# A change to a kernel

A Trainium2 kernel in raw Bass. Each change is traced through the code before it is run; then its result is given, and at the end why.

## The inputs

From the reference program:

~~~python
D_MODEL = 1024
BATCH = 1
SEQ = 1024
DEPTH = 1
GRID_W = 64
CTX_LEN = 256
EPS = 1e-6
MLA_HEADS = 4
MLA_Q_LORA = 256
MLA_KV_LORA = 128
MLA_NOPE = 128
MLA_ROPE = 64
MLA_V = 128
MLA_WIDTH = MLA_HEADS * MLA_V
ROPE_BASE = 10000.0
ATTN_BLOCK = 128
HG_HEADS = 4
HG_K = 128
HG_V = 64
HG_WIDTH = HG_HEADS * HG_V
HG_CHUNK = 64
FN_GROUPS = 4
FN_GROUP_DIM = 64
FN_WIDTH = FN_GROUPS * FN_GROUP_DIM
MIX_WIDTH = MLA_WIDTH + HG_WIDTH + FN_WIDTH
FFN_HIDDEN = -(-8 * D_MODEL // (3 * 256)) * 256
O_CQ = 0
O_CKV = O_CQ + MLA_Q_LORA
O_KR = O_CKV + MLA_KV_LORA
O_HQ = O_KR + MLA_ROPE
O_HFF = O_HQ + HG_HEADS * HG_K
O_HFB = O_HFF + HG_HEADS * HG_K
O_HI = O_HFB + HG_HEADS * HG_K
O_HG = O_HI + HG_WIDTH
O_FN = O_HG + HG_WIDTH
IN_WIDTH = O_FN + FN_WIDTH
HEAD_DIM = 64
MIX_WIDTH_2 = D_MODEL
ATTN_HEADS = 6
ATTN_KV_HEADS = 2
ATTN_GROUP = ATTN_HEADS // ATTN_KV_HEADS
ATTN_WIDTH = ATTN_HEADS * HEAD_DIM
ATTN_KV_WIDTH = ATTN_KV_HEADS * HEAD_DIM
WINDOW = 128
BLOCK_Q = 128
def setup_inputs(seed=0):
    out = dict(first_inputs(seed))
    for name, value in second_inputs(seed + 1).items():
        if name != "x":
            out[name + "_2"] = value
    return out
def setup_inputs(seed=0):
    import zlib
    import numpy as np
    out = dict(_drawn_inputs(seed))
    spreads = {}
    factors = {'ctx': 4.06,
     'norm1_g': 5.566,
     'norm2_g': 3.125,
     'q_norm_g': 8.0,
     'kv_norm_g': 8.0,
     'hg_norm_g': 8.0,
     'attn_q_norm_2': 6.173,
     'attn_k_norm_2': 5.729,
     'attn_sinks_2': 59.68,
     'rwkv_k_k_2': 73.348,
     'rwkv_ln_b_2': 33.71,
     'mem_norm_g_2': 6.994,
     'mem_q_norm_2': 8.0,
     'mem_k_norm_2': 8.0,
     'conv_b_2': 11.948,
     'rel_bias_2': 4.845,
     'rwkv_w2_2': 8.0,
     'rwkv_a2_2': 3.13,
     'rwkv_k_a_2': 4.911,
     'rwkv_ln_w_2': 6.316,
     'ffn_norm_g_2': 2.743}
    for name, (base, spread) in spreads.items():
        noise = np.random.default_rng([zlib.crc32(name.encode()), seed]).standard_normal(out[name].shape)
        drawn = base * np.exp(spread * noise) if base else spread * noise
        out[name] = __import__('jax').numpy.asarray(drawn.astype(out[name].dtype))
    for name, factor in factors.items():
        out[name] = (out[name] * factor).astype(out[name].dtype)
    return out
~~~

## The kernel

This version passes the check below. Parts that the changes do not touch are left out, as marked.

~~~python
import math
from contextlib import ExitStack
import concourse.bass as bass
from concourse import mybir
F32 = mybir.dt.float32
F32R = mybir.dt.float32r
COLS = 53184
U8 = mybir.dt.uint8
I32 = mybir.dt.int32
ALU = mybir.AluOpType
ACT = mybir.ActivationFunctionType
AX = mybir.AxisListType.X
T = 1024
TC = 256
TT = T + TC
SLOT = 2048
NSLOT = 3
VECS = {}
def vec_layout(names):
    at = 0
    for name, n in names:
        VECS[name] = (at, n)
# ... lines 23 to 29 stand in the diff
]
NVEC = vec_layout(VEC_NAMES)
NVEC8 = -(-NVEC // 8) * 8
class Plan:
    def __init__(self):
# ... lines 35 to 47 left out
    def at(self, key):
        return self.sem, self.counts.get(key, 0) if self.plan.counting else self.counts[key]
# ... lines 50 to 54 left out
    def wait_ge(self, sem, count):
        if self.seen.get(id(sem), 0) < count:
            self.seen[id(sem)] = count
            self.eng.wait_ge(sem, count)
# ... lines 59 to 80 left out
def emit(nc, D, ctx):
# ... lines 82 to 84 left out
    def rounded(at, n=1):
# ... lines 86 to 89 left out
    ps = ctx.enter_context(nc.psum_tensor("ps", [128, 4096], F32))
    def cols(a, n):
        return ar[:, a:a + n]
    class Region:
        def __init__(self, at, end=COLS):
# ... lines 95 to 100 left out
        def tile(self, n):
            return cols(self.take(n), n)
    plan = Plan()
    def sig(name, unit=1):
        return Sig(plan, ctx.enter_context(nc.semaphore(name)), unit)
    product = sig("product")
    a_evac, a_hi, a_sq, a_rstd, a_norm = sig("a_evac"), sig("a_hi"), sig("a_sq"), sig("a_rstd"), sig("a_norm")
    a_gate, a_exp, a_step = sig("a_gate"), sig("a_exp"), sig("a_step")
    v_evac, v_lo, v_norm, v_res = sig("v_evac"), sig("v_lo"), sig("v_norm"), sig("v_res")
    v_soft, v_gate, v_state, v_step = sig("v_soft"), sig("v_gate"), sig("v_state"), sig("v_step")
    evac = (a_evac, v_evac)
# ... lines 112 to 117 stand in the diff
    of_act = [a_evac, a_hi, a_sq, a_rstd, a_norm, a_gate, a_exp, a_step]
    of_dve = [v_evac, v_lo, v_norm, v_res, v_soft, v_gate, v_state, v_step]
    low = Region(0)
    vec = low.tile(NVEC)
    IDN = low.tile(128)
    ONE = low.tile(128)
    BLK = low.tile(128)
    small = low.tile(256)
    ring = [low.tile(SLOT) for _ in range(NSLOT)]
    mod = low.tile(96)
    mix0 = low.take(8192)
    mix = cols(mix0, 8192)
    H = low.at
    FT = H + 8192
    hxt = [cols(H + k * 1024, 1024) for k in range(8)]
    hx = cols(H, 8192)
    hlo = rounded(H, 8)
    mlo = rounded(mix0, 8)
    mixt = [cols(mix0 + k * 1024, 1024) for k in range(8)]
# ... lines 137 to 139 left out
    def v(name, i=0):
        return vec[:, VECS[name][0] + i:VECS[name][0] + i + 1]
    eps = v("eps")
    def mcol(part, k, c=0):
        i = 2 * (8 * part + k) + c
        return mod[:, i:i + 1]
# ... lines 146 to 149 left out
    for m in range(0, 16, 2):
        fetch(("mod", m), D["w_mod"][m // 2])
# ... lines 152 to 194 left out
    def slot(name, c=0, n=SLOT):
        return ring[fetch_at[name] % NSLOT][:, c:c + n]
    def landed(name):
        i = fetch_at[name]
        return ring_in[i % NSLOT].at(i)
    def releases(name, *by):
        freed_by[fetch_at[name]] = by
    bank_of = {}
    def bank(key, n=512):
        b = bank_of[key]
        return ps[:, b * 512:b * 512 + n]
    stage_end = {}
    r0 = Region(H + 16384)
    ohr, relb, bst = r0.tile(384), r0.tile(6), r0.tile(2304)
    WORK = H + 10240
    hc = cols(FT, 2048)
    hct = [hc[:, k * 256:(k + 1) * 256] for k in range(8)]
# ... lines 212 to 218 stand in the diff
    cq, cosb, sinb = mix[:, 4096:6144], mix[:, 6144:7168], mix[:, 7168:8192]
    cqt = [cq[:, 0:1024], cq[:, 1024:2048]]
    r1 = Region(WORK)
    ckv, kpe, rb = r1.tile(1280), r1.tile(1280), r1.tile(1280)
    vt = r1.tile(5120)
# ... lines 224 to 229 stand in the diff
    r3 = Region(WORK)
    masks = r3.tile(14 * 32).bitcast(U8)
    wide_masks = mix[:, 4096:5888].bitcast(I32)
    it = r3.tile(2560)
    O = mix[:, 6144:8192]
# ... lines 235 to 241 left out
    zg = cols(zs_at, 2048)
    St = [mix[:, 4096:4608], mix[:, 4608:5120]]
    tots = [small[:, 64:74], small[:, 74:84]]
    S0s = [small[:, 96:160], small[:, 160:224]]
# ... lines 246 to 257 left out
    acts = [cols(a, 1024) for a in act_at]
# ... lines 259 to 338 left out
    def tensor_program(pe):
# ... lines 340 to 342 left out
        def claim(key, b, *by):
            for s, k in freed.get(b, ()):
                pe.wait_ge(*s.at(k))
            freed[b] = by
            bank_of[key] = b
            return ps[:, b * 512:b * 512 + 512]
        def next_of(banks):
            banks = tuple(banks)
            turn[banks] = turn.get(banks, -1) + 1
            return banks[turn[banks] % len(banks)]
        ALL = range(8)
        def dot(o, pairs):
            for n, (lhs, rhs) in enumerate(pairs):
                ins = M.matmul(o, lhs, rhs, start=n == 0, stop=n == len(pairs) - 1)
            return ins
# ... lines 358 to 369 left out
        def sums(tag, nk, width, sq, ones, banks=ALL):
            blocks = split_blocks(width)
            held = [claim(("sum", tag, a), next_of(banks), (a_rstd, ("ln", tag, a))) for a, n in blocks]
            for k in range(nk):
                pe.wait_ge(*a_sq.at((tag, k)))
                for (a, n), o in zip(blocks, held):
# ... lines 376 to 392 stand in the diff
            for hh in range(6):
# ... lines 394 to 405 stand in the diff
                w = slot(("wi", tile // 2), 1024 * (tile % 2), 1024)
                for n_, (a, n) in enumerate(split_blocks(width)):
                    key = ("in", tile, a)
                    if of == "kr":
                        by = (a_evac, key) if a == 1024 else (v_evac, key)
                    else:
                        by = (evac[n_ % 2], key)
                    o = claim(key, next_of(ALL), by)
# ... lines 414 to 420 left out
                if tile % 2 or tile == 4:
                    releases(("wi", tile // 2), (product, key))
            sums("cq", 2, T, sq_1, ONE)
            sums("ckv", 1, TT, sq_1, ONE)
            pe.wait_ge(*landed("uq"))
            for m in range(8):
                w = slot("uq", m * 256, 256)
                for n_, (a, n) in enumerate(TB):
                    key = ("uq", m, a)
                    o = claim(key, next_of(ALL), (evac[n_] if m < 4 else v_evac, key))
# ... lines 431 to 435 left out
            releases("uq", (product, key))
            pe.wait_ge(*landed("ukv"))
            pe.wait_ge(*v_norm.at(("ckv", 0)))
            w = slot("ukv")
# ... lines 440 to 449 left out
            releases("ukv", (product, key))
        def attention():
            OT = (6, 7)
            def scores(u):
# ... lines 454 to 461 left out
                for a, n in TTB:
                    ins = dot(o[:, a:a + n], [(q1, kn[:, hh * 1280 + a:hh * 1280 + a + n]), (q2, kpe[r, a:a + n])])
                ins.then_inc(*product(("s", u)))
            def turned(u):
                pe.wait_ge(*v_soft.at(("p", u)))
                for n_, (a, n) in enumerate(TTB):
                    key = ("pt", u, a)
                    o = claim(key, next_of(OT), (evac[(u + n_) % 2], key))
# ... lines 470 to 472 left out
            def values(u):
# ... lines 474 to 477 left out
                o = claim(key, next_of(OT), (evac[u % 2], key))
                dot(o[:, 0:128], [(vt[:, c * 512 + hh * 128:c * 512 + hh * 128 + 128], Tb[u % 2][:, c * 128:c * 128 + 128])
                                  for c in range(10)]).then_inc(*product(key))
            for u in range(34):
                if u < 32:
                    scores(u)
                if 1 <= u < 33:
# ... lines 485 to 492 stand in the diff
            w = slot("hi")
            for c in range(10):
                key = ("hi", c)
                o = claim(key, next_of(ALL), (evac[c % 2], key))
                dot(o[:, 0:256], [(hsrc(k, c * 128, 128), w[:, k * 256:k * 256 + 256]) for k in range(8)]
                    ).then_inc(*product(key))
            releases("hi", (product, key))
            def inputs_of(hh):
                for part in range(3):
                    tile = 6 + 3 * hh + part
                    name = ("wi", tile // 2)
                    pe.wait_ge(*landed(name))
                    w = slot(name, 1024 * (tile % 2), 1024)
                    for n_, (a, n) in enumerate(TB if part == 0 else TTB):
                        key = ("hin", hh, part, a)
                        o = claim(key, next_of(HP), (a_evac if part == 0 else evac[(part + 1 + n_) % 2], key))
                        dot(o[:, 0:n], [(w[:, k * 128:k * 128 + 128], hsrc(k, a, n)) for k in range(8)]
                            ).then_inc(*product(key))
                        if tile % 2:
                            releases(name, (product, key))
                        yield
            def gates_and_fourier():
                name = ("wi", 9)
                pe.wait_ge(*landed(name))
                for m in range(2):
                    w = slot(name, 1024 * m, 1024)
                    for a in (0, 512):
                        key = ("hg", m, a)
                        o = claim(key, next_of(HP), (a_evac, key))
                        dot(o, [(w[:, k * 128:k * 128 + 128], hsrc(k, a, 512)) for k in range(8)]).then_inc(*product(key))
                        yield
                releases(name, (product, key))
                pe.wait_ge(*landed("fn"))
                w = slot("fn")
# ... lines 527 to 593 left out
        def readout_and_fourier():
# ... lines 595 to 604 left out
            pe.wait_ge(*table_in.at("wf"))
            for j in range(2):
                pe.wait_ge(*tile_in[j].at(("dft", j)))
# ... lines 608 to 682 left out
        def second_inputs():
# ... lines 684 to 703 left out
            for c in range(8):
# ... lines 705 to 711 left out
                dot(o[:, 0:128], pr).then_inc(*product(key))
            head_sums(("head", 5), 1, 1024)
            sums("mem", 8, 256, sq_6, ONE)
            pe.wait_ge(*landed("mk"))
# ... lines 716 to 724 left out
            pe.wait_ge(*landed("mv"))
# ... lines 726 to 736 left out
        def windows():
            OT = (6, 7)
            def scores(u):
# ... lines 740 to 743 left out
                o3 = ps[:, b * 512:b * 512 + nh * 256].rearrange("p (h j) -> p h j", h=nh)
# ... lines 745 to 804 left out
        def rwkv():
            BP, BF = range(4), range(4, 8)
            pe.wait_ge(*table_in.at("rst"))
            pe.wait_ge(*a_step.at("lora"))
            def prepare(p):
# ... lines 810 to 817 left out
                pe.wait_ge(*a_step.at(("k2", p)))
# ... lines 819 to 999 left out
    def scalar_program(act):
        A = act.eng
        def split(name):
            n = split_at[name]
            i, c, w_ = split_of[n]
            act.wait_ge(*ring_in[i % NSLOT].at(i))
# ... lines 1006 to 1020 left out
                act.wait_ge(*a_rstd.at(("ln", tag, a)))
                A.activation(dst[:, a:a + n], dst[:, a:a + n], ACT.Exp, scale=-0.5).then_inc(*a_rstd(("rs", tag, a)))
        def tile_roots(tag, nk, width, dst, scale, e):
            roots(tag, width, dst, scale, e, lambda a: ("sums", tag, nk - 1))
        def copy(key, out, in_):
# ... lines 1026 to 1033 stand in the diff
                act.wait_ge(*tile_in[k].at(("x", k)))
                squares("x", k, hxt[k], 1024, sq_0)
            tile_roots("x", 8, 1024, rx, 1.0 / 1024, eps)
            act.wait_ge(*table_in.at("ctx"))
            for k in range(8):
# ... lines 1039 to 1046 left out
            act.wait_ge(*skew_out.at(0))
# ... lines 1048 to 1072 left out
        def attention():
            scale = 1.0 / math.sqrt(192)
            for u in range(34):
# ... lines 1076 to 1082 left out
                if u < 32:
# ... lines 1084 to 1087 left out
                    A.activation(Pb[u % 2][:, 0:TT], bank(("s", u), TT), ACT.Exp, bias=nb, scale=scale,
                                 accum_out=sm).then_inc(*a_exp(u))
# ... lines 1090 to 1092 left out
        def hgrn():
            for c in range(0, 10, 2):
                copy(("hi", c), it[:, c * 256:c * 256 + 256], bank(("hi", c), 256))
            def inputs_of(hh):
                for part in range(3):
                    for n_, (a, n) in enumerate(TB if part == 0 else TTB):
# ... lines 1099 to 1101 left out
                        if part == 0:
                            act.wait_ge(*product.at(key))
                            A.activation(qs[hh % 2][:, a:a + n], bank(key, n), ACT.Silu).then_inc(*a_evac(key))
# ... lines 1105 to 1107 left out
            def gates_and_fourier():
                for m in range(2):
                    for a in (0, 512):
# ... lines 1111 to 1113 left out
                        A.activation(zg[:, m * 1024 + a:m * 1024 + a + 512], bank(key), ACT.Silu).then_inc(*a_evac(key))
# ... lines 1115 to 1119 left out
            def direction(hh, d):
# ... lines 1121 to 1127 left out
                A.activation(t1b, z, ACT.Abs).then_inc(*a_step())
                act.wait_ge(*a_step.last())
                A.activation(t1b, t1b, ACT.Exp, scale=-1.0).then_inc(*a_step())
                act.wait_ge(*a_step.last())
                A.activation(t1b, t1b, ACT.Ln, bias=v("one")).then_inc(*a_step(("ln", hh, d)))
# ... lines 1133 to 1159 left out
        def readout_and_fourier():
            act.wait_ge(*v_state.at(("o", 3)))
            A.activation(sqo, O, ACT.Square).then_inc(*a_step("sqo"))
            act.wait_ge(*v_step.at("ms"))
            A.activation(ms, ms, ACT.Ln, bias=eps, scale=1.0 / 64).then_inc(*a_step())
            act.wait_ge(*a_step.last())
            A.activation(ms, ms, ACT.Exp, scale=-0.5).then_inc(*a_step("ms"))
# ... lines 1167 to 1194 left out
        def up_1():
            for m in range(22):
# ... lines 1197 to 1199 left out
                for a in (0, 512):
                    key = ("gu", 1, m, 0, a)
                    act.wait_ge(*product.at(key))
                    A.activation(acts[m][:, a:a + 512], bank(key), ACT.Silu).then_inc(*a_evac(key))
        def up_2():
            for m in range(22):
                for half, x in ((0, stage), (1, acts[m])):
# ... lines 1207 to 1216 left out
                    if half == 0:
                        act.wait_ge(*v_evac.at(name))
                        A.activation(x, x, ACT.Silu).then_inc(*a_step(("silu", m)))
# ... lines 1220 to 1235 left out
        def second_inputs():
# ... lines 1237 to 1271 left out
            act.wait_ge(*table_in.at("mem"))
# ... lines 1273 to 1284 left out
        def windows():
            for u in range(18):
# ... lines 1287 to 1295 left out
                if u < 16:
                    nh, x, n, rows = shape(u)
                    o3 = bank(("w", u), nh * 256).rearrange("p (h j) -> p h j", h=nh)[:, :, 256 - n:256]
# ... lines 1299 to 1303 left out
                    for hh in range(nh):
                        ins = A.activation(pb[:, hh, :], pb[:, hh, :] if u < 8 else o3[:, hh, :], ACT.Exp,
                                           bias=sl[:, 8 + hh:9 + hh], scale=1.0 if u < 8 else 0.125,
                                           accum_out=sl[:, 16 + hh:17 + hh])
# ... lines 1308 to 1310 left out
                if u >= 2 and u % 2 == 0:
                    w = u - 2
                    nh, x, n, rows = shape(w)
                    m0 = 0 if w < 8 else 6144
# ... lines 1315 to 1326 left out
        def rwkv():
            A.activation(lora[0:32, :], lora[0:32, :], ACT.Tanh).then_inc(*a_step())
            A.activation(lora[64:128, :], lora[64:128, :], ACT.Sigmoid).then_inc(*a_step("lora"))
            def prepare(p):
# ... lines 1331 to 1341 left out
                A.activation(e1, k, ACT.Square, scale=v("kk", p)).then_inc(*a_step(("k2", p)))
                yield
                act.wait_ge(*v_evac.at(("k2", p, 512)))
                A.activation(e2, e2, ACT.Sqrt).then_inc(*a_step(("root", p)))
# ... lines 1346 to 1423 left out
    def vector_program(dve):
        V = dve.eng
# ... lines 1426 to 1435 left out
            V.tensor_tensor(lo_, x, hi.bitcast(F32), ALU.subtract).then_inc(*v_lo((tag, k)))
        def copy(key, out, in_):
            dve.wait_ge(*product.at(key))
            V.tensor_copy(out, in_).then_inc(*v_evac(key))
        def normed(key, x, r, gain, *tags):
# ... lines 1441 to 1459 stand in the diff
            V.scalar_tensor_tensor(gx, sc1[:, 0, :], 1.0, g1v, ALU.add, ALU.mult).then_inc(*v_step())
            V.scalar_tensor_tensor(gc, sc1[:, 1, :], 1.0, g1v, ALU.add, ALU.mult).then_inc(*v_step())
            dve.wait_ge(*v_step.last())
            for k in range(8):
                normed(("x", k), hxt[k], rx, gx[:, k:k + 1], ("rs", "x", 0), ("rs", "x", 512))
            for k in range(8):
                normed(("ctx", k), hct[k], rc, gc[:, k:k + 1], ("rs", "ctx", 0))
            dve.wait_ge(*skew_out.at(0))
# ... lines 1468 to 1470 left out
        def rope_second(key, dst, o, tmp, a, n, done):
# ... lines 1472 to 1474 left out
            V.tensor_tensor(dst[:, a:a + n], dst[:, a:a + n], tmp[:, a:a + n], ALU.add).then_inc(*v_step(done))
        def mla_inputs():
# ... lines 1477 to 1479 left out
            dve.wait_ge(*table_in.at("rope"))
# ... lines 1481 to 1484 left out
            for k in range(2):
                normed(("cq", k), cqt[k], rb[:, 0:1024], v("gq", k), ("rs", "cq", 0), ("rs", "cq", 512))
            normed(("ckv", 0), ckv, rb, v("gkv"), ("rs", "ckv", 0), ("rs", "ckv", 512), ("rs", "ckv", 1024))
# ... lines 1488 to 1503 left out
        def attention():
            scale = 1.0 / math.sqrt(192)
            for u in range(34):
# ... lines 1507 to 1520 left out
                    hh, qb = units[u - 2]
                    copy(("o", u - 2), mix[:, hh * 1024 + qb * 128:hh * 1024 + qb * 128 + 128], bank(("o", u - 2), 128))
                if u < 32:
                    dve.wait_ge(*a_exp.at(u))
# ... lines 1525 to 1532 stand in the diff
            for c in range(1, 10, 2):
                copy(("hi", c), it[:, c * 256:c * 256 + 256], bank(("hi", c), 256))
            def inputs_of(hh):
                for part in range(3):
# ... lines 1537 to 1550 left out
            def direction(hh, d):
# ... lines 1552 to 1554 left out
                dve.wait_ge(*a_step.at(("ln", hh, d)))
# ... lines 1556 to 1561 left out
                for c in range(10):
# ... lines 1563 to 1565 left out
                    ins = V.tensor_tensor_scan(bc_, ONE, gc_, 0.0, ALU.mult, ALU.add)
# ... lines 1567 to 1600 left out
                for lv in range(8):
# ... lines 1602 to 1620 left out
                    for half in range(2):
# ... lines 1622 to 1629 left out
                        else:
                            dve.wait_ge(*v_state.at(("sc", hh, d, lv - 1, half)))
                            m0 = (7 * d + lv - 1) * 128
# ... lines 1633 to 1642 left out
        def readout_and_fourier():
            o3 = O.rearrange("p (n v) -> p n v", v=64)
            dve.wait_ge(*a_step.at("sqo"))
            V.tensor_reduce(ms, sqo.rearrange("p (n v) -> p n v", v=64), AX, ALU.add).then_inc(*v_step("ms"))
            dve.wait_ge(*a_step.at("ms"))
# ... lines 1648 to 1655 left out
                    V.scalar_tensor_tensor(mix[:, 4096 + a:4096 + a + 512], bank(key), v("ghg", m), zg[:, a:a + 512],
                                           ALU.mult, ALU.mult).then_inc(*v_evac(key))
# ... lines 1658 to 1669 left out
        def residual(key, m, a, gate):
            x = hxt[m][:, a:a + 512]
            dve.wait_ge(*product.at(key))
            if gate is None:
                V.tensor_tensor(x, bank(key), x, ALU.add).then_inc(*v_res(key))
            else:
                V.scalar_tensor_tensor(x, bank(key), gate, x, ALU.mult, ALU.add).then_inc(*v_res(key))
        def out_projection(tag, gate, gain, shift):
# ... lines 1678 to 1680 left out
            for m in range(8):
                if m < 7:
                    split(("wo", tag, m + 1))
                dve.wait_ge(*tile_in[m].at(("res", tag, m)))
# ... lines 1685 to 1688 left out
            for k in range(9):
                if k < 8:
                    dve.wait_ge(*tile_out[k].at(("save", tag, k)))
# ... lines 1692 to 1705 left out
        def up_2():
            for m in range(22):
                for half, x in ((0, stage), (1, acts[m])):
# ... lines 1709 to 1715 left out
                    V.scalar_tensor_tensor(x[:, 1:1024], o[:, 0:1023], v("cw", 44 + mm), x[:, 1:1024],
                                           ALU.mult, ALU.add).then_inc(*v_step())
                    dve.wait_ge(*v_step.last())
                    V.scalar_tensor_tensor(x[:, 2:1024], o[:, 0:1022], v("cw", mm), x[:, 2:1024],
                                           ALU.mult, ALU.add).then_inc(*v_evac(name))
                dve.wait_ge(*v_evac.last())
                dve.wait_ge(*a_step.at(("silu", m)))
                V.tensor_tensor(acts[m], acts[m], stage, ALU.mult).then_inc(*v_gate(("act", 2, m)))
        def down(tag, gate):
            split(("dn", tag, 0, 0))
            for part in range(3):
# ... lines 1727 to 1729 left out
                for m in range(8):
# ... lines 1731 to 1734 left out
                    dve.wait_ge(*tile_in[m].at(("act", tag, m)))
# ... lines 1736 to 1739 left out
        def second_inputs():
# ... lines 1741 to 1744 left out
            for k in range(9):
                if k < 8:
                    dve.wait_ge(*tile_out[k].at(("x2", k)))
# ... lines 1748 to 1772 left out
        def windows():
            dve.wait_ge(*bias_in.at("sink"))
            b6 = bias.rearrange("p (h j) -> p h j", h=6)
            parts = {}
            for u in range(18):
# ... lines 1778 to 1790 left out
                if u < 16:
# ... lines 1792 to 1795 left out
                    if u < 8:
                        V.scalar_tensor_tensor(pb, s3, 0.125, b6[:, :, 256 - n:256], ALU.mult,
                                               ALU.add).then_inc(*v_soft(("b", u)))
# ... lines 1799 to 1809 left out
                if u >= 2 and u % 2:
                    w = u - 2
                    nh_, _, _, rows_ = shape(w)
                    m0 = 0 if w < 8 else 6144
# ... lines 1814 to 1816 left out
                if u < 16:
                    dve.wait_ge(*a_exp.at(("w", u)))
                    if u < 8:
                        dve.wait_ge(*a_exp.at(("sink", u)))
                        V.tensor_tensor(sm, sm, sl[:, 32:32 + nh], ALU.add).then_inc(*v_step())
# ... lines 1822 to 1826 left out
        def raws():
            V.tensor_scalar(omu, muc, -1.0, 1.0, ALU.mult, ALU.add)
            V.tensor_scalar(oka, vec[:, VECS["ka"][0]:VECS["ka"][0] + 3], -1.0, 1.0, ALU.mult,
                            ALU.add).then_inc(*v_step("mu"))
            split(("pj", 7))
            for n_, m in enumerate(raw_order):
# ... lines 1833 to 1837 left out
                V.scalar_tensor_tensor(x[:, 1:1024], bank(name, 1024)[:, 0:1023], v("mu", m), x[:, 1:1024],
                                       ALU.mult, ALU.add).then_inc(*v_evac(name))
        def rwkv():
            dve.wait_ge(*table_in.at("rst"))
            def prepare(p):
# ... lines 1843 to 1851 left out
                dve.wait_ge(*a_step.at(("root", p)))
# ... lines 1853 to 1860 left out
                V.tensor_tensor_scan(cc, rst64, sg, 0.0, ALU.mult, ALU.add).then_inc(*v_step())
                V.tensor_scalar(aa, aa, v("ka", p), oka[:, p:p + 1], ALU.mult, ALU.add).then_inc(*v_step())
# ... lines 1863 to 1875 left out
                V.tensor_tensor(fac[:, 0:15], fac[:, 0:15], c3[:, 1:16, 31], ALU.add).then_inc(*v_step(("fac", p)))
# ... lines 1877 to 1897 left out
            def group(p, j, qd):
# ... lines 1899 to 1911 left out
                V.tensor_tensor(th(TN), th(TN), bc4(IDN), ALU.add).then_inc(*v_step())
                V.tensor_tensor(th(TT_), th(AT), bc4(M_UP[1]), ALU.mult).then_inc(*v_step())
                dve.wait_ge(*v_step.last())
                V.tensor_tensor(th(TT_), th(TT_), bc4(IDN), ALU.add).then_inc(*v_step())
# ... lines 1916 to 1918 left out
                for Lv in (2, 4, 8, 16, 32):
# ... lines 1920 to 1924 left out
                    V.tensor_tensor(th(Yp), th(bank(key)), bc4(IDN), ALU.add).then_inc(*v_evac(key))
# ... lines 1926 to 1936 left out
                V.tensor_tensor(th(MT[R, c0:c0 + 512], 64), th(bank(("mt", g_))[R, :], 64),
                                bc4(IDN[:, 64 * j:64 * j + 64], R, 8, 64), ALU.add).then_inc(*v_state(("mt", g_)))
# ... lines 1939 to 1944 left out
                V.tensor_tensor(r[R, c0:c0 + 512], r[R, c0:c0 + 512], bank(("ru", g_))[R, :],
                                ALU.add).then_inc(*v_state(("ru", g_)))
            def finish(p):
# ... lines 1948 to 1951 left out
                for c in range(1, 15):
# ... lines 1953 to 1956 left out
                    V.scalar_tensor_tensor(SS[:, (c + 1) * 64:(c + 2) * 64], bank(key)[:, 0:64], fac[:, c:c + 1],
                                           NN[:, c * 64:c * 64 + 64], ALU.mult, ALU.add).then_inc(*v_state(key))
# ... lines 1959 to 1961 left out
                for n_, a in enumerate((0, 512)):
# ... lines 1963 to 1965 left out
                    V.scalar_tensor_tensor(ya, bank(key), -1.0 / 64, ya, ALU.mult, ALU.add).then_inc(*v_evac(key))
# ... lines 1967 to 1972 left out
                V.scalar_tensor_tensor(y_f, y_f, v("lnb", p), bonus, ALU.add, ALU.add).then_inc(*v_step())
# ... lines 1974 to 1992 left out
        sc2 = mod[:, 64:80].rearrange("p (m c) -> p c m", c=2)
        V.scalar_tensor_tensor(g2, sc2[:, 0, :], 1.0, vec[:, VECS["g2"][0]:VECS["g2"][0] + 8], ALU.add,
                               ALU.mult).then_inc(*v_step())
        dve.wait_ge(*v_step.last())
        out_projection(1, lambda m: mcol(2, m), lambda k: g2[:, k:k + 1], True)
# ... lines 1998 to 2004 left out
        stage_done(dve, ("dve", "raws", 0))
        rwkv()
        out_projection(2, lambda m: None, lambda k: v("ffg", k), False)
        up_2()
# ... lines 2009 to 2014 stand in the diff
        G.dma_start(relb[0:33, :], D["relb"]).then_inc(*bias_in("relb"))
        for k in range(8):
            G.dma_start(hxt[k], D["xT"][128 * k:128 * k + 128, :]).then_inc(*tile_in[k](("x", k)))
        G.dma_start(hc.rearrange("p (k t) -> p k t", k=8),
                    D["ctxT"].rearrange("(k p) t -> p k t", p=128)).then_inc(*table_in("ctx"))
        pool.wait_ge(*evac[0].at(("skew", 4)))
        pool.wait_ge(*evac[1].at(("skew", 5)))
        G.dma_start(D["skew"].rearrange("h (q m) -> q h m", m=384),
                    bst.rearrange("p (h m) -> p h m", h=6)).then_inc(*skew_out(0))
        pool.wait_ge(*table_in.at("ctx"))
        G.dma_start(cosb, D["rope"][0]).then_inc(*table_in())
        G.dma_start(sinb, D["rope"][1]).then_inc(*table_in("rope"))
        stage_over(pool, "attention", 0)
        G.dma_start(wide_masks, D["hmask"]).then_inc(*table_in("masks"))
        stage_over(pool, "hgrn", 0)
        for j in range(2):
            G.dma_start(dft[j], D["dft"][j]).then_inc(*tile_in[j](("dft", j)))
        G.dma_start(fmat, D["fmat"]).then_inc(*table_in())
        G.dma_start(wf, D["w_f"]).then_inc(*table_in("wf"))
        def block(tag, x_from, saved, last_up):
            for k in range(8):
                G.dma_start(hxt[k], x_from[128 * k:128 * k + 128, :]).then_inc(*tile_in[k](("res", tag, k)))
            for k in range(8):
                pool.wait_ge(*v_res.at(("wo", tag, k, 512)))
                G.dma_start(saved[128 * k:128 * k + 128, :], hxt[k]).then_inc(*tile_out[k](("save", tag, k)))
            pool.wait_ge(*product.at(last_up))
            for k in range(8):
                pool.wait_ge(*tile_out[k].at(("save", tag, k)))
                G.dma_start(hxt[k], saved[128 * k:128 * k + 128, :]).then_inc(*tile_in[k](("act", tag, k)))
        stage_over(pool, "mixed", 1)
        block(1, D["xT"], D["x1"], ("gu", 1, 21, 1, 512))
        for k in range(8):
            pool.wait_ge(*v_norm.at(("fin", k)))
            G.dma_start(D["x2"][128 * k:128 * k + 128, :], hxt[k]).then_inc(*tile_out[k](("x2", k)))
        pool.wait_ge(*v_lo.at(("h2", 7)))
        G.dma_start(bias.rearrange("p (h j) -> p h j", h=6),
                    D["skew"][:, 127:127 + 128 * 383].rearrange("h (q m) -> q h m", m=383)[:, :, 0:256]
                    ).then_inc(*bias_in())
        G.dma_start(sink, D["sink"]).then_inc(*bias_in("sink"))
        G.dma_start(memx.rearrange("p (k t) -> p k t", k=8),
                    D["memT"].rearrange("(k p) t -> p k t", p=128)).then_inc(*table_in("mem"))
        stage_over(pool, "raws", 0)
        G.dma_start(lw, D["lora"]).then_inc(*table_in())
        G.dma_start(rmask, D["rmask"]).then_inc(*table_in())
        G.dma_start(rst64, D["rst64"]).then_inc(*table_in("rst"))
        stage_over(pool, "rwkv", 0)
        for k in range(8):
            pool.wait_ge(*tile_out[k].at(("x2", k)))
        block(2, D["x2"], D["x3"], ("gu", 2, 21, 1))
        for i in range(4):
            pool.wait_ge(*v_res.at(("dn", 2, 2, 2 * i + 1, 512)))
            G.dma_start(D["out"][256 * i:256 * i + 256, :].rearrange("(k p) t -> p k t", p=128),
                        hx[:, 2048 * i:2048 * i + 2048].rearrange("p (k t) -> p k t", k=2)).then_inc(*out_done(i))
        pool.wait_ge(*out_done.at(3))
    def sync_program(sp):
        for i, src in enumerate(fetches):
            if i == n_before_rwkv:
                stage_over(sp, "rwkv", 0)
            if i >= NSLOT:
                for s, k in freed_by[i - NSLOT]:
                    sp.wait_ge(*s.at(k))
            sp.eng.dma_start(ring[i % NSLOT][:, 0:src.shape[1]], src).then_inc(*ring_in[i % NSLOT](i))
# ... lines 2077 to 2083 stand in the diff
        for s in signals:
            s.n = 0
        for program, engine, own in programs:
            seq = Seq(silent if plan.counting else engine)
            for s in own:
                s.by = seq
            program(seq)
def weights(np, w, cols=None):
    if cols is not None:
        w = w[:, cols]
    K, M = w.shape
    return np.ascontiguousarray(w.reshape(K // 128, 128, M // 128, 128).transpose(2, 1, 0, 3)).reshape(M // 128, 128, K)
def pairs(np, t):
    n, p, w = t.shape
    return np.ascontiguousarray(t.reshape(n // 2, 2, p, w).transpose(0, 2, 1, 3)).reshape(n // 2, p, 2 * w)
def wide(np, w):
    K, M = w.shape
    return np.ascontiguousarray(w.reshape(K // 128, 128, M).transpose(1, 0, 2)).reshape(128, K // 128 * M)
def layout(x):
    import numpy as np
    f = np.float32
    a = {k: np.asarray(t) for k, t in x.items()}
    def col(t):
        return np.ascontiguousarray(t.reshape(-1, 128).T)
    m = {}
    m["xT"] = np.ascontiguousarray(a["x"][0].T)
# ... lines 2110 to 2116 stand in the diff
        "one": np.ones((128, 1), f), "eps": np.full((128, 1), 1e-6, f), "geps": np.full((128, 1), 64e-5, f),
        "mixg": col(a["mix_norm_g_2"][0]), "memg": col(a["mem_norm_g_2"][0]),
        "aqg": np.concatenate([a["attn_q_norm_2"][0]] * 2)[:, None],
        "akg": np.concatenate([a["attn_k_norm_2"][0]] * 2)[:, None],
        "mqg": np.concatenate([a["mem_q_norm_2"][0]] * 2)[:, None],
        "mkg": np.concatenate([a["mem_k_norm_2"][0]] * 2)[:, None],
        "mu": col(a["rwkv_mu_2"][0]), "w0": col(a["rwkv_w0_2"][0]), "a0": col(a["rwkv_a0_2"][0]),
        "kk": col(a["rwkv_k_k_2"][0]), "ka": col(a["rwkv_k_a_2"][0]), "rk": col(a["rwkv_r_k_2"][0]),
        "lnw": col(a["rwkv_ln_w_2"][0]), "lnb": col(a["rwkv_ln_b_2"][0]), "ffg": col(a["ffn_norm_g_2"][0]),
        "cw": np.ascontiguousarray(a["conv_w_2"][0].reshape(3, 44, 128).transpose(2, 0, 1)).reshape(128, 132),
        "cb": col(a["conv_b_2"][0]),
    }
    m["vecs"] = np.concatenate([V[n] for n, _ in VEC_NAMES], 1)
    i = np.arange(128)
# ... lines 2131 to 2137 stand in the diff
    r = np.arange
    cols = [r(384), kr, kr, kr[swap], kr[swap], kr, kr]
    for hh in range(4):
        cols += [448 + hh * 128 + r(128), 960 + hh * 128 + r(128), 1472 + hh * 128 + r(128)]
    cols += [2240 + r(256)]
    wi = weights(np, w, np.concatenate(cols))
    wi = np.concatenate([wi, wi[:1]]) if wi.shape[0] % 2 else wi
    m["w_in"] = pairs(np, wi)
# ... lines 2146 to 2149 left out
    cols = np.concatenate([hd[k] + r(128) for k in range(4)] + pe + [p[swap] for p in pe])
    m["w_uq"] = weights(np, a["w_uq"][0], cols).transpose(1, 0, 2).reshape(128, 2048)
    cols = np.concatenate([k * 256 + r(128) for k in range(4)] + [k * 256 + 128 + r(128) for k in range(4)])
    m["w_ukv"] = a["w_ukv"][0][:, cols]
# ... lines 2154 to 2156 left out
    ang = np.concatenate([rows[:, None] * inv] * 2 + [colp[:, None] * inv] * 2, 1)
    sgn = np.where(r(64) % 32 < 16, -1, 1).astype(f)
    m["rope"] = np.stack([np.tile(np.cos(ang).T, (2, 1)), np.tile((np.sin(ang) * sgn).T, (2, 1))]).astype(f)
    hm = []
    for d in range(2):
        for lv in range(1, 8):
            Lh = 64 >> (lv - 1)
            k = (i[:, None] // (2 * Lh) == i[None] // (2 * Lh)) & (i[:, None] % (2 * Lh) < Lh) & (i[None] % (2 * Lh) >= Lh)
            hm.append(k if d == 0 else k.T)
    m["hmask"] = np.concatenate(hm, 1).astype(np.int32)
# ... lines 2167 to 2169 left out
    for fnc in (np.cos, np.sin):
        t = fnc(ph).astype(f).reshape(8, 128, 1024)[:, :, :512]
        tab.append(np.ascontiguousarray(t.transpose(1, 0, 2)).reshape(128, 4096))
# ... lines 2173 to 2184 left out
    cols = [r(384), 384 + r(64), 384 + r(64), 448 + r(64), 448 + r(64), 1920 + r(256), 640 + 1152 + r(128)]
# ... lines 2186 to 2222 left out
    D = {}
    for k, t in m.items():
        D[k] = nc.dram_tensor("in_" + k, list(t.shape), mybir.dt.from_np(t.dtype), kind="ExternalInput").ap()
    for k in ("x1", "x2", "x3"):
        D[k] = nc.dram_tensor(k, [1024, 1024], F32, kind="Internal").ap()
# ... lines 2228 to 2232 left out
~~~

## The check

Each version is built for the chip and then run in the instruction-level simulator with its race detector on. The run must end, and the outputs must be finite and agree with the reference within bounds. A version can fail by a data race, a semaphore race, a deadlock, NaN or inf, wrong values, a read of memory that it has not written, or a refusal by the build. The simulator fills memory that was never written with NaN and refuses most reads of bytes that still belong to an earlier tile.

## Change 1, to the kernel above

~~~diff
--- before.py
+++ after.py
@@ -23,7 +23,7 @@
         at += n
     return at
 VEC_NAMES = [
-    ("c", 16), ("bmod", 48), ("g1", 8), ("g2", 8), ("gq", 2), ("gkv", 1), ("ghg", 2), ("gfin", 8),
+    ("bmod", 48), ("g1", 8), ("g2", 8), ("gq", 2), ("gkv", 1), ("ghg", 2), ("gfin", 8),
     ("one", 1), ("eps", 1), ("geps", 1),
     ("mixg", 8), ("memg", 8), ("aqg", 1), ("akg", 1), ("mqg", 1), ("mkg", 1), ("mu", 10), ("w0", 3), ("a0", 3),
     ("kk", 3), ("ka", 3), ("rk", 3), ("lnw", 3), ("lnb", 3), ("ffg", 8), ("cw", 132), ("cb", 44),
@@ -112,6 +112,7 @@
     ring_in = [sig(f"ring_in{i}", 16) for i in range(NSLOT)]
     tile_in = [sig(f"tile_in{i}", 16) for i in range(8)]
     tile_out = [sig(f"tile_out{i}", 16) for i in range(8)]
+    c_in = sig("c_in", 16)
     const_in, bias_in, skew_out, table_in = sig("const_in", 16), sig("bias_in", 16), sig("skew_out", 16), sig("table_in", 16)
     out_done = sig("out_done", 16)
     of_pe = [product]
@@ -212,7 +213,6 @@
     r0 = Region(WORK)
     sq_0 = [r0.tile(1024), r0.tile(1024)]
     rx, rc = r0.tile(1024), r0.tile(256)
-    cs = small[:, 0:16]
     gx, gc, g2 = small[:, 16:24], small[:, 24:32], small[:, 32:40]
     def hsrc(k, a, n):
         return hxt[k][:, a:a + n] if a < 1024 else hct[k][:, a - 1024:a - 1024 + n]
@@ -224,6 +224,9 @@
     sq_1 = [vt[:, 0:1280], vt[:, 1280:2560]]
     qn, qpe, kn = r1.tile(4096), r1.tile(2048), r1.tile(5120)
     st = r1.tile(64)
+    c_rows = [r1.tile(1024), r1.tile(1024)]
+    c_both = cols(r1.at - 2048, 2048)
+    unused = [r1.tile(1024), r1.tile(1024)]
     Pb = [mix[:, 6144:7424], ckv]
     Tb = [rb, cq[:, 0:1280]]
     units = [(hh, qb) for hh in range(4) for qb in range(8)]
@@ -376,17 +379,6 @@
                     ins = M.matmul(o[:, 0:n], ones, sq[k % 2][:, a:a + n], start=k == 0, stop=k == nk - 1,
                                    skip_group_check=True)
                 ins.then_inc(*product(("sums", tag, k)))
-        def modulation(m0, m1, banks):
-            o = claim(("mod", m0), next_of(banks), (v_step, ("mod", m0)))
-            for m in range(m0, m1, 2):
-                pe.wait_ge(*landed(("mod", m)))
-                w = slot(("mod", m))
-                for j in range(2):
-                    c = 2 * (m + j)
-                    ins = dot(o[:, c:c + 2], [(w[:, (j * 8 + k) * 128:(j * 8 + k + 1) * 128], cs[:, 2 * k:2 * k + 2])
-                                              for k in range(8)])
-                ins.then_inc(*product(("mod", m)))
-                releases(("mod", m), (product, ("mod", m)))
         def start_and_norm():
             pe.wait_ge(*const_in.at("cst"))
             pe.wait_ge(*bias_in.at("relb"))
@@ -394,12 +386,8 @@
                 o = claim(("skew", hh), next_of(ALL), (evac[hh % 2], ("skew", hh)))
                 M.matmul(o[:, 0:384], relb[0:33, hh:hh + 1].to_broadcast([33, 128]), ohr[0:33, :],
                          start=True, stop=True).then_inc(*product(("skew", hh)))
-            pe.wait_ge(*a_step.at("cs"))
-            modulation(0, 6, ALL)
             sums("x", 8, 1024, sq_0, ONE)
-            modulation(6, 12, ALL)
             sums("ctx", 8, 256, sq_0, ONE)
-            modulation(12, 16, ALL)
         def mla_inputs():
             for tile, width, of in ((0, T, "cq"), (1, T, "cq"), (2, TT, "ckv"), (3, TT, "kr"), (4, T, "kr")):
                 pe.wait_ge(*landed(("wi", tile // 2)))
@@ -485,8 +473,6 @@
                     turned(u - 1)
                 if u >= 2:
                     values(u - 2)
-                if u % 2 == 0 and u < 32:
-                    modulation(16 + u, 18 + u, OT)
         def hgrn():
             HK, H8, HP, HO = ((0, 1), (2, 3)), ((0, 1), (2, 3)), (4, 5), (6, 7)
             pe.wait_ge(*landed("hi"))
@@ -1026,8 +1012,9 @@
             act.wait_ge(*product.at(key))
             A.activation(out, in_, ACT.Copy).then_inc(*a_evac(key))
         def start_and_norm():
+            act.wait_ge(*c_in.at("c"))
+            A.activation(c_both, c_both, ACT.Silu).then_inc(*a_step("c"))
             act.wait_ge(*const_in.at("cst"))
-            A.activation(cs, vec[:, 0:16], ACT.Silu).then_inc(*a_step("cs"))
             for hh in range(0, 6, 2):
                 copy(("skew", hh), bst[:, hh * 384:hh * 384 + 384], bank(("skew", hh), 384))
             for k in range(8):
@@ -1441,19 +1428,32 @@
             for tag in tags:
                 dve.wait_ge(*a_rstd.at(tag))
             V.scalar_tensor_tensor(x, x, gain, r, ALU.mult, ALU.mult).then_inc(*v_norm(key))
-        def modulated(m0, m1):
-            dve.wait_ge(*product.at(("mod", m1 - 2)))
-            o3 = bank(("mod", m0))[:, 2 * m0:2 * m1].rearrange("p (m c) -> p m c", c=2)
+        def modulation(m, nc_):
+            name = ("mod", m - m % 2)
+            dve.wait_ge(*landed(name))
+            w = slot(name, 1024 * (m % 2), 1024)
+            for c in range(nc_):
+                j = c if nc_ == 2 else m % 2
+                before = ("mod", m - 1, c) if nc_ == 2 or m == 17 else ("mod", m - 2, c)
+                if m > (0 if nc_ == 2 else 16):
+                    dve.wait_ge(*v_step.at(before))
+                V.scalar_tensor_tensor(unused[j], w, 1.0, c_rows[c], ALU.mult, ALU.mult,
+                                       accum_out=mod[:, 2 * m + c:2 * m + c + 1]).then_inc(*v_step(("mod", m, c)))
+            if m % 2:
+                releases(name, (v_step, ("mod", m, nc_ - 1)))
+        def biased(m0, m1, nc_):
+            m3 = mod[:, 2 * m0:2 * m1].rearrange("p (m c) -> p m c", c=2)[:, :, 0:nc_]
             bm = vec[:, VECS["bmod"][0] + m0:VECS["bmod"][0] + m1].rearrange("p (m c) -> p m c", c=1)
-            V.tensor_tensor(mod[:, 2 * m0:2 * m1].rearrange("p (m c) -> p m c", c=2), o3,
-                            bm.to_broadcast([128, m1 - m0, 2]), ALU.add).then_inc(*v_step(("mod", m0)))
+            dve.wait_ge(*v_step.at(("mod", m1 - 1, nc_ - 1)))
+            V.tensor_tensor(m3, m3, bm.to_broadcast([128, m1 - m0, nc_]), ALU.add).then_inc(*v_step(("bmod", m0)))
         def start_and_norm():
             dve.wait_ge(*const_in.at("cst"))
             for hh in range(1, 6, 2):
                 copy(("skew", hh), bst[:, hh * 384:hh * 384 + 384], bank(("skew", hh), 384))
-            modulated(0, 6)
-            modulated(6, 12)
-            modulated(12, 16)
+            dve.wait_ge(*a_step.at("c"))
+            for m in range(16):
+                modulation(m, 2)
+            biased(0, 16, 2)
             dve.wait_ge(*v_step.last())
             sc1 = mod[:, 16:32].rearrange("p (m c) -> p c m", c=2)
             g1v = vec[:, VECS["g1"][0]:VECS["g1"][0] + 8]
@@ -1525,8 +1525,9 @@
                     V.reciprocal(rs, sm).then_inc(*v_step())
                     dve.wait_ge(*v_step.last())
                     V.tensor_scalar(Pb[u % 2][:, 0:TT], Pb[u % 2][:, 0:TT], rs, None, ALU.mult).then_inc(*v_soft(("p", u)))
-                if u % 2 == 0 and u < 32:
-                    modulated(16 + u, 18 + u)
+                if u < 32:
+                    modulation(16 + u, 1)
+            biased(16, 48, 1)
         def hgrn():
             dve.wait_ge(*table_in.at("masks"))
             V.tensor_copy(masks, wide_masks).then_inc(*v_step("masks"))
@@ -2009,6 +2010,7 @@
         down(2, lambda m: None)
     def gpsimd_program(pool):
         G = pool.eng
+        G.dma_start(c_both, D["c"]).then_inc(*c_in("c"))
         G.dma_start(vec, D["vecs"]).then_inc(*const_in())
         G.dma_start(cols(NVEC8, 384), D["cst"]).then_inc(*const_in("cst"))
         G.dma_start(ohr[0:33, :], D["onehot"]).then_inc(*bias_in())
@@ -2077,7 +2079,7 @@
     silent = Silent()
     programs = ((tensor_program, nc.tensor, of_pe), (scalar_program, nc.scalar, of_act),
                 (vector_program, nc.vector, of_dve), (gpsimd_program, nc.gpsimd, ()), (sync_program, nc.sync, ()))
-    signals = [*of_pe, *of_act, *of_dve, *ring_in, *tile_in, *tile_out, const_in, bias_in, skew_out, table_in, out_done]
+    signals = [*of_pe, *of_act, *of_dve, *ring_in, *tile_in, *tile_out, c_in, const_in, bias_in, skew_out, table_in, out_done]
     for i in range(len(fetches)):
         freed_by[i] = ()
     for plan.counting in (True, False):
@@ -2110,7 +2112,6 @@
     m["ctxT"] = np.ascontiguousarray(a["ctx"][0].T)
     m["memT"] = np.ascontiguousarray(a["mem_2"][0].T)
     V = {
-        "c": np.stack([col(a["c"][0]), col(a["c_ctx"])], -1).reshape(128, 16),
         "bmod": col(a["b_mod"][0]), "g1": col(a["norm1_g"][0]), "g2": col(a["norm2_g"][0]),
         "gq": col(a["q_norm_g"][0]), "gkv": col(a["kv_norm_g"][0]), "ghg": col(a["hg_norm_g"][0]),
         "gfin": col(a["final_norm_g"]),
@@ -2131,7 +2132,8 @@
     eye = np.eye(128, dtype=f)
     blk = (i[:, None] // 64 == i[None] // 64).astype(f)
     m["cst"] = np.concatenate([eye, np.ones((128, 128), f), blk], 1)
-    m["w_mod"] = pairs(np, weights(np, a["w_mod"][0]))
+    m["c"] = np.tile(np.concatenate([a["c"][0], a["c_ctx"]])[None], (128, 1))
+    m["w_mod"] = pairs(np, np.ascontiguousarray(a["w_mod"][0].T).reshape(48, 128, 1024))
     w = a["w_in"][0]
     swap = np.arange(64) ^ 16
     kr = 384 + np.arange(64)
~~~

### Trace

**Step 1. Hunks in order.**
- `VEC_NAMES` loses `("c", 16)`, so every offset in `vec` drops by 16.
- A semaphore `c_in` with unit 16 is added and listed in `signals`.
- `cs` (in `small`) goes.
- `r1` gains `c_rows` (2 × 1024), the alias `c_both`, and `unused` (2 × 1024).
- The tensor engine's `modulation` and its four call sites go, with their PSUM claims.
- ScalarE runs Silu on `c_both` in place and signals `a_step("c")`.
- VectorE gets `modulation` and `biased` in place of `modulated`. Calls are 16 with two columns at the start, then one per `u` in attention.
- The pool queue loads `c_both` first.
- The host layout drops `V["c"]`, adds `m["c"]` and transposes `w_mod`.

**Step 2. Does the constant block still land on `IDN`?** The load goes to `cols(NVEC8, 384)`, while `IDN` comes from `low.tile(128)` after `vec = low.tile(NVEC)`. Before, the first row gives 93, the second 3, the third 36 and the fourth 199, so NVEC is 331 and NVEC8 336. Now they are 315 and 320. The body of `take` is left out. The old version passes with IDN at 336 from 331, which fits rounding to 8 or 16 but not to 32. Either sends 315 to 320, so the two addresses still agree. `V` and `VEC_NAMES` lose the same entry, and the host concatenates by name.

**Step 3. Where do the new tiles lie?** `low` sums to 320 + 384 + 256 + 6144 + 96 + 8192 = 15392 = H, so WORK is 25632. In `r1`: 3840, +5120, +10240 + 1024 (qn, qpe and kn total 11264), +64, giving 20288. Hence `c_rows` is 45920..47968 and `unused` 47968..50016, below COLS 53184. `c_both = cols(r1.at - 2048, 2048)` is evaluated after `c_rows` and before `unused`, so it is exactly the two rows.

**Step 4. Does anything else live there before attention ends?** `sq_0`, `rx` and `rc` take WORK..WORK+3328. `ohr`, `relb` and `bst` start at H+16384 = WORK+6144 and need about 2700. `hc` ends at WORK. `Pb` and `Tb` are views of `mix`, `ckv`, `rb` and `cq`. All are clear of WORK+20288. The `hgrn` region `r3` reuses the space later. `biased(16, 48, 1)` waits `("mod", 47, 0)` inside `attention()`, so the reads of `c_rows` end within that stage. The stage helpers are left out.

**Step 5. Who writes `c_both` before it is read?** The pool issues `G.dma_start(c_both, D["c"]).then_inc(*c_in("c"))`. ScalarE waits `c_in.at("c")`, the full 16 of the only DMA on that semaphore. It then does Silu and increments `a_step`. VectorE waits `a_step.at("c")` before `modulation(0, 2)`. The old `"cs"` key had its one printed waiter on the tensor engine, and that wait is removed too. ScalarE still waits `const_in` before `eps` and the rest.

**Step 6. Layout of the values.** `m["c"]` is 128 copies of c followed by c_ctx, 2048 columns, so `c_rows[0]` is c and `c_rows[1]` is c_ctx. The old `col(a["c_ctx"])` had no index, which suits a one-dimensional 1024 vector, so `concatenate` has matching ranks; its declaration is not printed. `a["w_mod"][0].T` is 6144 × 1024. Reshaped, block m partition p holds the weights of output 128m + p. `pairs` gives (24, 128, 2048), with tile m at column `1024 * (m % 2)`, exactly the slot read. The dot over the free dimension is output 128m + p, and it goes to column 2m + c, which `mcol` reads as `2 * (8 * part + k) + c`. The old layout matched the same index.

**Step 7. The instruction.** `scalar_tensor_tensor(unused[j], w, 1.0, c_rows[c], mult, mult, accum_out=...)` has two SBUF tensor inputs from partition 0, an immediate, and fp32 output of 1024 elements. That starts both inputs in one quadrant, so the hang the Trainium skill describes for differing quadrants does not arise. Whether `accum_out` here sums the products is not stated by the Trainium skill for this instruction; a running sum is the natural reading, and this remains a residual doubt.

**Step 8. Are the writes to `unused` ordered?** With m < 16, j = c. For m = 0 there is no earlier writer. For m = 1, c = 0 it waits `("mod", 0, 0)`; for m = 15, c = 1 it waits `("mod", 14, 1)`. At m = 16, j = 0 has no wait. The last writer is (15, 0), and `biased(0, 16, 2)` waited for (15, 1), a later count on the same semaphore. At m = 17, j = 1, last written by (15, 1), already waited; the named wait (16, 0) is harmless. At m = 18 it waits (16, 0), the last writer of `unused[0]`; at 47 it waits (45, 0). Every overwrite is ordered by a wait.

**Step 9. `biased` and its readers.** It waits the last accumulator, which covers all earlier `v_step` counts. Operands are [128, 16, 2] at the start and [128, 32, 1] later, with `bm` broadcast likewise. `dve.wait_ge(*v_step.last())` precedes the reads of `sc1`. Odd columns for m ≥ 16 are now never written. Do readers touch them? `biased` slices `0:nc_`; `g2` takes `sc2[:, 0, :]`; `mcol(2, m)` defaults to c = 0. Other late uses are left out. The final `biased` lacks an immediate wait, but `masks` work and many later `v_step` waits lie before `g2` and the gates.

**Step 10. Ring slots.** VectorE waits `landed(name)` and, at odd m, registers `(v_step, ("mod", m, nc_ - 1))`. That count includes the even tile's reads, so the sync queue cannot overwrite early. The sync program runs last in `programs`, so `freed_by` is set by then. Keys such as `("mod", 1, 1)` are unique.

**Step 11. Can a cycle form?** The first eight fetches need only VectorE, which needs the skew products, `a_step("c")` and the loads. Tensor-engine skew banks are 0 to 5, the x sums take 6 and 7, and ctx takes 0 once `a_evac` has freed skew 0. ScalarE proceeds to squares without VectorE's modulation. In attention, `modulation(16 + u, 1)` waits for a fetch freed by an earlier modulation or by finished projections. `hi` waits only on modulations that run before VectorE reaches `hgrn`. Exact fetch order is left out, but the pair order 16, 18, … 46 is unchanged. Removed PSUM claims took their frees with them, and `next_of` still cycles consistently.

**Step 12. Weighing.** No fault is found. The riskiest new access is the reuse of `unused` across the switch from two columns to one at m = 16 and 17, closed by `dve.wait_ge(*v_step.at(("mod", m1 - 1, nc_ - 1)))`. Left over are the accumulation meaning of `accum_out` and the unprinted stage lines. The forecast is that the version passes.

Verdict before the run: it passes the check (chance of passing: 84 in 100).

### Result

The version passed the check. It also gave the right result on a Trainium2 chip.

## Why change 1 passed

A near version failed with a data race:

~~~text
RaceCondition: Single-core race (core 0)
WRITE(ar_49) without proper synchronization with prior op WRITE(ar_49) which is DVE instruction #4, but this WRITE is only synchronized with DVE instructions through #0.
[cut]
~~~

From that version to this one:

~~~diff
--- before.py
+++ after.py
@@ -227,5 +227,5 @@
     c_rows = [r1.tile(1024), r1.tile(1024)]
     c_both = cols(r1.at - 2048, 2048)
-    unused = r1.tile(1024)
+    unused = [r1.tile(1024), r1.tile(1024)]
     Pb = [mix[:, 6144:7424], ckv]
     Tb = [rb, cq[:, 0:1280]]
@@ -1434,13 +1434,16 @@
             w = slot(name, 1024 * (m % 2), 1024)
             for c in range(nc_):
-                ins = V.scalar_tensor_tensor(unused, w, 1.0, c_rows[c], ALU.mult, ALU.mult,
-                                             accum_out=mod[:, 2 * m + c:2 * m + c + 1])
-            ins.then_inc(*v_step(("mod", m)))
+                j = c if nc_ == 2 else m % 2
+                before = ("mod", m - 1, c) if nc_ == 2 or m == 17 else ("mod", m - 2, c)
+                if m > (0 if nc_ == 2 else 16):
+                    dve.wait_ge(*v_step.at(before))
+                V.scalar_tensor_tensor(unused[j], w, 1.0, c_rows[c], ALU.mult, ALU.mult,
+                                       accum_out=mod[:, 2 * m + c:2 * m + c + 1]).then_inc(*v_step(("mod", m, c)))
             if m % 2:
-                releases(name, (v_step, ("mod", m)))
+                releases(name, (v_step, ("mod", m, nc_ - 1)))
         def biased(m0, m1, nc_):
             m3 = mod[:, 2 * m0:2 * m1].rearrange("p (m c) -> p m c", c=2)[:, :, 0:nc_]
             bm = vec[:, VECS["bmod"][0] + m0:VECS["bmod"][0] + m1].rearrange("p (m c) -> p m c", c=1)
-            dve.wait_ge(*v_step.at(("mod", m1 - 1)))
+            dve.wait_ge(*v_step.at(("mod", m1 - 1, nc_ - 1)))
             V.tensor_tensor(m3, m3, bm.to_broadcast([128, m1 - m0, nc_]), ALU.add).then_inc(*v_step(("bmod", m0)))
         def start_and_norm():
~~~

The near version broke on the discarded product output: thirty-two `scalar_tensor_tensor` calls in the two-column phase (16 values of m, two each) and thirty-two in the one-column phase all need somewhere to write 1024 columns nobody reads. `unused` now has two tiles, and `dve.wait_ge(*v_step.at(before))` precedes every reuse but the one at m = 16. At m = 1, c = 0 it waits for ("mod", 0, 0); at m = 18 for ("mod", 16, 0). m = 16 has no such wait, but `biased(0, 16, 2)` already waited for ("mod", 15, 1), a later `v_step` count than ("mod", 15, 0).

The near version had one `unused` tile, no wait in the loop, and one `ins.then_inc` per m. Its message reports a write over DVE instruction #4 synchronized only through #0. The pair is not named by line; likely #4 is the m = 0, c = 0 call, after three skew copies, and the second writer is c = 1.

The deciding rule comes from the message: two VectorE writes to the same bytes need a semaphore wait or an explicit drain between them. The Vector skill page measures missing waits for a read after a write, not for two writes. No printed line reads `unused`, so harm on a chip from the near version is unproven; no chip run of it is shown.

The trace in hindsight. Step 8 decided it: it checks every reuse of `unused` and finds the wait, including the gap at m = 16. Recounted and right: 331 and 315 columns, H = 15392, WORK = 25632, `c_rows` 45920 to 47968, `unused` to 50016. Step 12 ranks the m = 16 switch as riskiest, while the near run failed, likely, at the first consecutive pair. The passing result settles that `accum_out` sums the products (step 7's doubt), the shape of `c_ctx` in step 6, and the late readers of `mod` in step 9. Steps 2, 4, 9 and 11 rested partly on left-out lines: `take`, the stage helpers, other uses of `mod`, the fetch order.

To carry over. When a Vector loop in raw Bass gains an output that nobody reads, still check each rewrite of that scratch tile for a semaphore wait that covers its previous writer (a later count of the same engine's compute serves, as at m = 16) or an explicit drain, also where the loop's column count changes.
